# A change to a kernel

A Trainium2 kernel in Tile. Each change is traced through the code before it is run; then its result is given, and at the end why.

## The inputs

From the reference program:

~~~python
D_MODEL = 1024
BATCH = 1
SEQ = 256
DEPTH = 1
MEM_LEN = 256
HEAD_DIM = 64
LRU_WIDTH = D_MODEL // 2
LRU_BLOCKS = 8
LRU_BLOCK_W = LRU_WIDTH // LRU_BLOCKS
CONV_W = 4
LRU_C = 8.0
MOBA_HEADS = 4
MOBA_WIDTH = MOBA_HEADS * HEAD_DIM
MOBA_BLOCK = 256
MOBA_TOPK = 3
Q_CHUNK = 128
MEM_HEADS = 4
MEM_WIDTH = MEM_HEADS * HEAD_DIM
MIX_WIDTH = LRU_WIDTH + MOBA_WIDTH + MEM_WIDTH
IN_WIDTH = 2 * LRU_WIDTH + 3 * MOBA_WIDTH + MEM_WIDTH
D_FF = ((8 * D_MODEL // 3 + 127) // 128) * 128
NORM_EPS = 1e-6
kernel_name = "hymba_rglru_moba_memxattn_macaron"
_drawn_inputs = setup_inputs
def setup_inputs(seed: int = 0) -> dict:
    key = jax.random.key(seed)
    ks = jax.random.split(key, 24)
    def normal(k, shape, scale):
        return jax.random.normal(k, shape, jnp.float32) * scale
    def gain(k, n):
        return 1.0 + 0.02 * jax.random.normal(k, (DEPTH, n), jnp.float32)
    u = jax.random.uniform(ks[12], (DEPTH, LRU_WIDTH), jnp.float32, minval=0.9, maxval=0.999)
    a0 = u ** (1.0 / LRU_C)
    lam = jnp.log(a0) - jnp.log1p(-a0)
    return {
        "x": normal(ks[0], (BATCH, SEQ, D_MODEL), 1.0),
        "mem": normal(ks[1], (BATCH, MEM_LEN, D_MODEL), 1.0),
        "ffn1_norm": gain(ks[2], D_MODEL),
        "ffn1_w_in": normal(ks[3], (DEPTH, D_MODEL, 2 * D_FF), D_MODEL ** -0.5),
        "ffn1_w_out": normal(ks[4], (DEPTH, D_FF, D_MODEL), D_FF ** -0.5),
        "mix_norm": gain(ks[5], D_MODEL),
        "mem_norm": gain(ks[6], D_MODEL),
        "w_in": normal(ks[7], (DEPTH, D_MODEL, IN_WIDTH), D_MODEL ** -0.5),
        "lru_conv_w": normal(ks[8], (DEPTH, CONV_W, LRU_WIDTH), CONV_W ** -0.5),
        "lru_conv_b": normal(ks[9], (DEPTH, LRU_WIDTH), 0.01),
        "lru_a_w": normal(ks[10], (DEPTH, LRU_BLOCKS, LRU_BLOCK_W, LRU_BLOCK_W), LRU_BLOCK_W ** -0.5),
        "lru_a_b": normal(ks[11], (DEPTH, LRU_BLOCKS, LRU_BLOCK_W), 0.01),
        "lru_x_w": normal(ks[13], (DEPTH, LRU_BLOCKS, LRU_BLOCK_W, LRU_BLOCK_W), LRU_BLOCK_W ** -0.5),
        "lru_x_b": normal(ks[14], (DEPTH, LRU_BLOCKS, LRU_BLOCK_W), 0.01),
        "lru_lambda": lam,
        "moba_q_norm": gain(ks[15], HEAD_DIM),
        "moba_k_norm": gain(ks[16], HEAD_DIM),
        "mem_w_kv": normal(ks[17], (DEPTH, D_MODEL, 2 * MEM_WIDTH), D_MODEL ** -0.5),
        "mem_q_norm": gain(ks[18], HEAD_DIM),
        "mem_k_norm": gain(ks[19], HEAD_DIM),
        "w_out": normal(ks[20], (DEPTH, MIX_WIDTH, D_MODEL), MIX_WIDTH ** -0.5),
        "ffn2_norm": gain(ks[21], D_MODEL),
        "ffn2_w_in": normal(ks[22], (DEPTH, D_MODEL, 2 * D_FF), D_MODEL ** -0.5),
        "ffn2_w_out": normal(ks[23], (DEPTH, D_FF, D_MODEL), D_FF ** -0.5),
    }
def setup_inputs(seed=0):
    import zlib
    import numpy as np
    out = dict(_drawn_inputs(seed))
    spreads = {}
    factors = {'ffn1_norm': 6.277,
     'mix_norm': 6.405,
     'mem_norm': 8.0,
     'lru_conv_b': 9.424,
     'lru_a_b': 64.0,
     'lru_x_b': 55.219,
     'moba_q_norm': 8.0,
     'moba_k_norm': 8.0,
     'mem_q_norm': 8.0,
     'mem_k_norm': 8.0,
     'ffn2_norm': 21.656}
    for name, (base, spread) in spreads.items():
        noise = np.random.default_rng([zlib.crc32(name.encode()), seed]).standard_normal(out[name].shape)
        drawn = base * np.exp(spread * noise) if base else spread * noise
        out[name] = __import__('jax').numpy.asarray(drawn.astype(out[name].dtype))
    for name, factor in factors.items():
        out[name] = (out[name] * factor).astype(out[name].dtype)
    return out
~~~

## The kernel

This version passes the check below.

~~~python
from contextlib import ExitStack, contextmanager
import concourse.bass as bass
import concourse.tile as tile
from concourse import mybir
from concourse._compat import with_exitstack
from concourse.masks import make_identity
F32 = mybir.dt.float32
F32R = mybir.dt.float32r
I32 = mybir.dt.int32
AF = mybir.ActivationFunctionType
OP = mybir.AluOpType
AX = mybir.AxisListType
P = 128
D = 1024
SEQ = 256
NT = SEQ // P
KT = D // P
DFF = 2816
FC = 256
NFC = DFF // FC
HD = 64
NH = 4
LRU = 512
CT = LRU // P
EPS = 1e-6
NEG = -1e30
RAW_BUFS = 3
HOOKS = (0, 6, 9)
HL_BUFS = 7
AHEAD = 3
POOL = ((0, 1), (), (), ())
PLAN = dict(mk0=7, mkT0=7, mk1=6, mkT1=5, lxT0=8, lxT1=9, conv0=8, conv1=8, conv2=9, conv3=9, gate_a=10, gate_x=10,
            lru0=13, lru1=14, lru2=15, lru3=15, lru4=18, lru5=19, qkT0=11, qkT1=11, moba_s0=11, moba_s1=11, moba_y=17,
            cT0=15, cT1=15, mem_s0=15, mem_s1=15, mem_y=17, out0=21, out1=21)
WIDE = (0, 0, 0, 0, 0)
ORDER = (0, 2, 1, 3)
GELU_C = 0.7978845608028654
GELU_K = 0.044715
@with_exitstack
def hymba_layer(ctx, tc, x, mem, ffn1_norm, ffn1_w_in, ffn1_w_out, mix_norm, mem_norm, w_in,
                lru_conv_w, lru_conv_b, lru_a_w, lru_a_b, lru_x_w, lru_x_b, lru_lambda,
                moba_q_norm, moba_k_norm, mem_w_kv, mem_q_norm, mem_k_norm, w_out,
                ffn2_norm, ffn2_w_in, ffn2_w_out, out):
    nc = tc.nc
    pool = lambda name, bufs=1, **kw: ctx.enter_context(tc.tile_pool(name=name, bufs=bufs, **kw))
    cst = pool("cst")
    rawp = pool("raw", RAW_BUFS)
    hlp = pool("hl", HL_BUFS)
    resp = pool("res", 4)
    xtp = pool("xt", 1)
    cm = pool("cm", 2)
    big = pool("big", 6)
    sm = pool("sm", 4)
    ps_h = pool("ps_h", 2, space=bass.MemoryType.PSUM)
    ps_t = pool("ps_t", 2, space=bass.MemoryType.PSUM)
    ps_o = pool("ps_o", 4, space=bass.MemoryType.PSUM)
    mm = nc.tensor.matmul
    x2d = x.rearrange("b s d -> (b s) d")
    mem2d = mem.rearrange("b s d -> (b s) d")
    out2d = out.rearrange("b s d -> (b s) d")
    @contextmanager
    def in_order():
        traced = nc.cur_bb.bb.instructions
        at = len(traced)
        yield
        last = {}
        for i in traced[at:]:
            if i.engine in last:
                tc.add_manual_dep(i, last[i.engine], mybir.DependencyInfo(
                    mybir.DependencyClass.NoSync, mybir.DependencyReason.DATA), reason="in_order")
            last[i.engine] = i.name
    now, marks, tasks = [0], {}, []
    def at(name, fn, *args):
        step = marks["kv"] + PLAN[name]
        if step <= now[0]:
            fn(*args)
        else:
            tasks.append((step, fn, args))
    def run_tasks():
        for task in sorted((t for t in tasks if t[0] <= now[0]), key=lambda t: t[0]):
            tasks.remove(task)
            task[1](*task[2])
    class Unit:
        def __init__(self, tiles, loads):
            self.tiles, self.loads, self.raw = tiles, loads, None
        def load(self, part=None):
            if self.raw is None:
                self.raw = rawp.tile([P, 2048], F32, name="raw")
                self.todo = self.loads(self.raw)
            n = len(self.todo) if part is None else part
            for dst, src in self.todo[:n]:
                nc.sync.dma_start(dst, src)
            self.todo = self.todo[n:]
        def halve(self, i, ways=1, pool_ways=()):
            raw = self.raw[:, i * 1024:(i + 1) * 1024]
            hi = hlp.tile([P, 1024], F32R, name="whi")
            lo = hlp.tile([P, 1024], F32R, name="wlo")
            for w in range(ways):
                s = slice(w * 1024 // ways, (w + 1) * 1024 // ways)
                nc.scalar.activation(hi[:, s], raw[:, s], AF.Copy)
                sub = nc.gpsimd.tensor_sub if w in pool_ways else nc.vector.tensor_sub
                sub(lo[:, s], raw[:, s], hi[:, s].bitcast(F32))
                k = self.tiles // 2
                yield hi.rearrange("p (k n) -> p k n", k=k), lo.rearrange("p (k n) -> p k n", k=k)
    def finish(steps):
        for u in steps:
            pass
        return u
    def in_unit(w, c0s, width, k0, single=False):
        wv = w[0].rearrange("(k p) n -> p k n", p=P)
        def loads(raw):
            v = raw.rearrange("p (k s w) -> p k s w", k=4, w=width)
            if single:
                wide = wv.rearrange("p k (s n) -> p k s n", s=len(c0s))[:, :, :, c0s[0]:c0s[0] + width]
                return [(v[:, k], wide[:, k0 + k]) for k in range(4)]
            return [(v[:, :, s], wv[:, k0:k0 + 4, c0:c0 + width]) for s, c0 in enumerate(c0s)]
        return Unit(4, loads)
    def out_unit(w, r0):
        wv = w[0, r0:r0 + 2 * P, :].rearrange("(k p) n -> p k n", p=P)
        return Unit(2, lambda raw: [(raw.rearrange("p (k n) -> p k n", k=2), wv)])
    def split(dh, dl, src):
        nc.scalar.activation(dh, src, AF.Copy)
        nc.vector.tensor_sub(dl, src, dh.bitcast(F32))
    def rsqrt(ss, n, count, out):
        v = sm.tile([P, n], F32, name="var", tag="var")
        nc.gpsimd.tensor_scalar(v, ss, 1.0 / count, EPS, op0=OP.mult, op1=OP.add)
        nc.gpsimd.tensor_tensor(out, v, mhalf[:, :n], op=OP.pow)
    def row_scale(a, name):
        scr = cm.tile([P, D], mybir.dt.bfloat16, name="scr", tag="scr", bufs=1)
        ss = sm.tile([P, 1], F32, name="ss", tag="ss")
        nc.scalar.activation(scr, a, AF.Square, accum_out=ss)
        keep = sm.tile([P, 1], F32, name=name, tag="keep", bufs=16)
        rsqrt(ss, 1, D, keep)
        return keep
    def transposed(a, g, t, pre, src_pool=None):
        return finish(transposed_steps(a, g, t, pre, src_pool))
    def transposed_steps(a, g, t, pre, src_pool=None):
        pl = src_pool or xtp
        h = pl.tile([P, KT, P], F32R, name=f"{pre}h{t}", tag=f"xh{t}" if src_pool is None else "big")
        l = pl.tile([P, KT, P], F32R, name=f"{pre}l{t}", tag=f"xl{t}" if src_pool is None else "big")
        ps, ss = [], []
        for b in range(2):
            p = ps_t.tile([P, 4, P], F32, name="tp", tag="tp")
            ps.append(p)
            for k in range(4):
                nc.tensor.transpose(p[:, k, :], a[:, (4 * b + k) * P:(4 * b + k + 1) * P], ident)
            yield h, l
        for b in range(2):
            s = cm.tile([P, 4, P], F32, name="xg", tag="xg")
            ss.append(s)
            nc.vector.tensor_mul(s, ps[b], g[:, 4 * b:4 * b + 4, None].to_broadcast([P, 4, P]))
            yield h, l
        for b in range(2):
            nc.scalar.activation(h[:, 4 * b:4 * b + 4, :], ss[b], AF.Copy)
            yield h, l
        for b in range(2):
            ks = slice(4 * b, 4 * b + 4)
            nc.vector.tensor_sub(l[:, ks, :], ss[b], h[:, ks, :].bitcast(F32))
            yield h, l
    stream = []
    def project(units, xT, use, wide=False):
        hs = {}
        high, low = ((0, 0),), ((0, 1), (1, 0))
        def part(q):
            def go(u, ts=range(NT), parts=high + low):
                for t in ts:
                    if t not in hs:
                        hs[t] = (ps_o if wide else ps_h).tile([P, 512], F32, name="h", tag="o" if wide else "h")
                    x = xT()[t]
                    for k in range(2):
                        for i, j in parts:
                            mm(hs[t], lhsT=x[i][:, 2 * q + k, :], rhs=u[j][:, k, :],
                               start=q == k == i == j == 0, stop=q == 3 and k == 1 and i == 1)
                    if q == 3:
                        use(t, hs[t])
            return go
        for q in range(4):
            stream.append((units[q // 2], q % 2, part(q)))
    def ffn(xT, rs, w1, w2, first, done, hooks={}):
        st = {}
        def begin():
            st["cx"] = ExitStack()
            st["ff"] = st["cx"].enter_context(tc.tile_pool(name="ff", bufs=2))
            st["rh"], st["rr"] = [], []
            for t in range(NT):
                a = sm.tile([P, 1], F32, name="rh", tag="keep", bufs=16)
                nc.vector.tensor_scalar(a, rs[t], 0.5, None, op0=OP.mult)
                b = sm.tile([P, 1], F32, name="rr", tag="keep", bufs=16)
                nc.vector.tensor_mul(b, a, rs[t])
                st["rh"].append(a)
                st["rr"].append(b)
            st["o"] = [[None, None], [None, None]]
        def use(c):
            def go(t, h):
                if c == 0 and t == 0:
                    begin()
                ff = st["ff"]
                th = ff.tile([P, FC], F32, name="th", tag="th")
                nc.scalar.activation(th, h[:, :FC], AF.Tanh, scale=st["rh"][t])
                s1 = ff.tile([P, FC], F32, name="s1", tag="s1")
                nc.vector.scalar_tensor_tensor(s1, th, 1.0, h[:, :FC], op0=OP.add, op1=OP.mult)
                g = ff.tile([P, FC], F32, name="g", tag="g", bufs=3)
                nc.vector.scalar_tensor_tensor(g, h[:, FC:], st["rr"][t], s1, op0=OP.mult, op1=OP.mult)
                st["g", c, t] = g
                if c == 0 and t == 1:
                    turn(0)
            return go
        def turn(c):
            ff = st["ff"]
            p = ps_t.tile([P, 2, NT, P], F32, name="tp", tag="tp")
            for t in range(NT):
                for k in range(2):
                    nc.tensor.transpose(p[:, k, t, :], st["g", c, t][:, k * P:(k + 1) * P], ident)
            gh = ff.tile([P, 2, NT, P], F32R, name="gh", tag="gh")
            gl = ff.tile([P, 2, NT, P], F32R, name="gl", tag="gl")
            split(gh, gl, p)
            st["gT", c] = gh, gl
        def rows(c, k, t, hfs, u):
            gh, gl = st["gT", c]
            for hf in hfs:
                if c == k == 0:
                    st["o"][t][hf] = ps_o.tile([P, 512], F32, name="o", tag="o")
            for g, parts in ((gh, (0, 1)), (gl, (0,))):
                for hf in hfs:
                    for j in parts:
                        mm(st["o"][t][hf], lhsT=g[:, k, t, :], rhs=u[j][:, 0, hf * 512:(hf + 1) * 512],
                           start=c == k == 0 and g is gh and j == 0, stop=c == NFC - 1 and k == 1 and g is gl)
        def second(c, k):
            def go(u):
                if c < NFC - 1:
                    for t in range(NT):
                        rows(c, k, t, (0, 1), u)
                    if k == (c < NFC - 2):
                        turn(c + 1)
                    if k == 1:
                        hooks.get(c, lambda: None)()
                elif k == 0:
                    st["u"] = u
                else:
                    for t in range(NT):
                        for hf in range(2):
                            rows(c, 0, t, (hf,), st["u"])
                            rows(c, 1, t, (hf,), u)
                        done(t, st["o"][t])
                    st["cx"].close()
            return go
        for c in range(NFC):
            units = [in_unit(w1, (c * FC, DFF + c * FC), FC, k0, first and c == 0) for k0 in (0, 4)]
            project(units, xT, use(c), c == 1)
            if c > 0:
                unit = out_unit(w2, (c - 1) * FC)
                stream.extend((unit, k, second(c - 1, k)) for k in range(2))
        unit = out_unit(w2, (NFC - 1) * FC)
        stream.extend((unit, k, second(NFC - 1, k)) for k in range(2))
    ident = cst.tile([P, P], F32, name="ident")
    make_identity(nc, ident)
    mhalf = cst.tile([P, 2 * NH], F32, name="mhalf")
    nc.gpsimd.memset(mhalf, -0.5)
    gr = cst.tile([KT, P], F32, name="g1r")
    xs, xT, r1 = [], [None, None], [None, None]
    def load_x(t):
        a = resp.tile([P, D], F32, name=f"x{t}", tag="res")
        for q in range(2):
            nc.sync.dma_start(a[:, q * 512:(q + 1) * 512], x2d[t * P:(t + 1) * P, q * 512:(q + 1) * 512])
        xs.append(a)
    def rows_T(rows, n, name):
        p = ps_t.tile([P, n], F32, name="tp", tag="tp")
        nc.tensor.transpose(p, rows, ident[:n, :n])
        c = cst.tile([P, n], F32, name=name)
        nc.vector.tensor_copy(c, p)
        return c
    cols = {}
    def later(fn, *args):
        last = {i.engine: i for i in nc.cur_bb.bb.instructions}
        with ExitStack() as st:
            for e in (mybir.EngineType.SP, mybir.EngineType.Pool):
                st.enter_context(tc.issue_after(last[e]))
            fn(*args)
    def parameters():
        srcs = (("g2", mix_norm.rearrange("o (k p) -> (o k) p", p=P), KT),
                ("gm", mem_norm.rearrange("o (k p) -> (o k) p", p=P), KT),
                ("g3", ffn2_norm.rearrange("o (k p) -> (o k) p", p=P), KT),
                ("lam", lru_lambda.rearrange("o (k p) -> (o k) p", p=P), CT),
                ("cb", lru_conv_b.rearrange("o (k p) -> (o k) p", p=P), CT),
                ("cw", lru_conv_w.rearrange("o j (k p) -> (o j k) p", p=P), 4 * CT),
                ("ba", lru_a_b.rearrange("o (c s) d -> (o c) (s d)", s=2), CT),
                ("bx", lru_x_b.rearrange("o (c s) d -> (o c) (s d)", s=2), CT),
                ("nq", moba_q_norm, 1), ("nk", moba_k_norm, 1), ("nmq", mem_q_norm, 1), ("nmk", mem_k_norm, 1))
        n = sum(s[2] for s in srcs)
        rows = cst.tile([n, P], F32, name="prm")
        at = 0
        for name, src, k in srcs:
            if k > 1:
                nc.sync.dma_start(rows[at:at + k, :], src)
            else:
                for i in range(2):
                    nc.sync.dma_start(rows[at:at + 1, i * HD:(i + 1) * HD], src)
            cols[name] = slice(at, at + k)
            at += k
        pt = rows_T(rows, n, "prmT")
        for name in cols:
            cols[name] = pt[:, cols[name]]
        for name, w in (("wa", lru_a_w), ("wx", lru_x_w)):
            wt = cst.tile([P, CT, P], F32, name=name)
            nc.gpsimd.memset(wt, 0.0)
            for i in range(2):
                nc.sync.dma_start(wt[i * HD:(i + 1) * HD, :, i * HD:(i + 1) * HD],
                                    w[0].rearrange("(c s) i o -> s i c o", s=2)[i])
            cols[name] = wt
        for name in ("ba", "bx"):
            h = cst.tile([P, CT], F32, name=name + "h")
            nc.vector.tensor_scalar(h, cols[name], 0.5, None, op0=OP.mult)
            cols[name + "h"] = h
        for name, q, k in (("gb", "nq", "nk"), ("gc", "nmq", "nmk")):
            h = cst.tile([P, 1], F32, name=name)
            nc.vector.scalar_tensor_tensor(h, cols[q], 0.125, cols[k], op0=OP.mult, op1=OP.mult)
            cols[name] = h
        lam = cols["lam"]
        t0 = cst.tile([P, CT], F32, name="sp0")
        nc.scalar.activation(t0, lam, AF.Abs)
        e0 = cst.tile([P, CT], F32, name="sp1")
        nc.scalar.activation(e0, t0, AF.Exp, scale=-1.0)
        d0 = cst.tile([P, CT], F32, name="sp2")
        nc.vector.tensor_scalar(d0, e0, 2.0, None, op0=OP.add)
        nc.vector.reciprocal(d0, d0)
        y0 = cst.tile([P, CT], F32, name="sp3")
        nc.vector.tensor_mul(y0, e0, d0)
        y2 = cst.tile([P, CT], F32, name="sp4")
        nc.vector.tensor_mul(y2, y0, y0)
        acc = cst.tile([P, CT], F32, name="sp5")
        nc.vector.tensor_scalar(acc, y2, 1.0 / 17, None, op0=OP.mult)
        for m in (15, 13, 11, 9, 7, 5, 3):
            nc.vector.scalar_tensor_tensor(acc, acc, 1.0 / m, y2, op0=OP.add, op1=OP.mult)
        nc.vector.scalar_tensor_tensor(acc, acc, 1.0, y0, op0=OP.add, op1=OP.mult)
        nl = cst.tile([P, CT], F32, name="sp6")
        nc.vector.tensor_scalar(nl, lam, -1.0, 0.0, op0=OP.mult, op1=OP.max)
        sp2 = cst.tile([P, CT], F32, name="sp7")
        nc.vector.scalar_tensor_tensor(sp2, acc, 2.0, nl, op0=OP.mult, op1=OP.add)
        spm4 = cst.tile([P, CT], F32, name="sp8")
        nc.vector.tensor_scalar(spm4, sp2, -4.0, None, op0=OP.mult)
        nc.vector.tensor_scalar(sp2, sp2, 2.0, None, op0=OP.mult)
        cols["sp2"], cols["spm4"] = sp2, spm4
        dist = cm.tile([P, P], F32, name="dist", tag="xg")
        nc.gpsimd.iota(dist, pattern=[[-1, P]], base=0, channel_multiplier=1, allow_small_or_imprecise_dtypes=True)
        b_diag = cst.tile([P, NH, P], F32, name="b_diag")
        b_low = cst.tile([P, NH, P], F32, name="b_low")
        for i, h in enumerate(ORDER):
            slope = 2.0 ** (-8.0 * (h + 1) / NH)
            nc.gpsimd.tensor_scalar(b_low[:, i, :], dist, -slope, -slope * P, op0=OP.mult, op1=OP.add)
            nc.gpsimd.tensor_scalar(b_diag[:, i, :], dist, -slope, None, op0=OP.mult)
            nc.gpsimd.affine_select(out=b_diag[:, i, :], in_=b_diag[:, i, :], compare_op=OP.is_ge, fill=NEG,
                                    base=0, pattern=[[-1, P]], channel_multiplier=1)
        cols["b_diag"], cols["b_low"] = b_diag, b_low
    x1, xT1, r2 = [None, None], [None, None], [None, None]
    def after1(t, o):
        x1[t] = resp.tile([P, D], F32, name=f"xb{t}", tag="res")
        for hf in range(2):
            cs = slice(hf * 512, (hf + 1) * 512)
            nc.vector.scalar_tensor_tensor(x1[t][:, cs], o[hf], 0.5, xs[t][:, cs], op0=OP.mult, op1=OP.add)
        xT1[t] = transposed(x1[t], cols["g2"], t, "b")
        r2[t] = row_scale(x1[t], f"r2_{t}")
    mT, rm = [None, None], [None, None]
    def memory(t):
        a = resp.tile([P, D], F32, name=f"mem{t}", tag="res")
        nc.sync.dma_start(a, mem2d[t * P:(t + 1) * P, :])
        mT[t] = transposed(a, cols["gm"], t, "m", big)
        rm[t] = row_scale(a, f"rm_{t}")
    ffn(lambda: xT, r1, ffn1_w_in, ffn1_w_out, True, after1,
        {HOOKS[0]: lambda: later(parameters), HOOKS[1]: lambda: later(memory, 0), HOOKS[2]: lambda: later(memory, 1)})
    mix = ExitStack()
    L = {}
    def heads_T(name, src, n, dsts):
        wk = L["wk"]
        s3 = src.rearrange("p (h d) -> p h d", d=HD)
        sq = wk.tile([P, n, HD], F32, name="hsq", tag=f"hsq{n}")
        nc.scalar.activation(sq, s3, AF.Square)
        ss = sm.tile([P, n], F32, name="hss", tag="hss")
        nc.vector.tensor_reduce(ss, sq, axis=AX.X, op=OP.add)
        r = sm.tile([P, n], F32, name="hr", tag="hr")
        rsqrt(ss, n, HD, r)
        nc.vector.tensor_mul(sq, s3, r[:, :, None].to_broadcast([P, n, HD]))
        at(name, turn_heads, sq.rearrange("p h d -> p (h d)"), n, dsts)
    def turn_heads(qf, n, dsts):
        p = ps_t.tile([P, n // 2, P], F32, name="tp", tag="tp")
        for j in range(n // 2):
            nc.tensor.transpose(p[:, j, :], qf[:, j * P:(j + 1) * P], ident)
        for i, (dst, gain) in enumerate(dsts):
            if gain is None:
                nc.scalar.activation(dst, p[:, 2 * i:2 * i + 2, :], AF.Copy)
            else:
                nc.scalar.activation(dst, p[:, 2 * i:2 * i + 2, :], AF.Copy, scale=gain[:, 0:1])
    def evac(h, r, name, tag="ev", bufs=3):
        e = L["wk"].tile([P, 512], F32, name=name, tag=tag, bufs=bufs)
        nc.scalar.activation(e, h, AF.Copy, scale=r)
        return e
    def use_kv(t, h):
        if t == 0:
            L["wk"] = mix.enter_context(tc.tile_pool(name="mx", bufs=2))
            L["mkT"] = L["wk"].tile([P, 2, SEQ], F32, name="mkT", tag="mkT", bufs=1)
            L["mv"] = []
        e = evac(h, rm[t], f"mkv{t}", tag="mkv", bufs=2)
        at(f"mk{t}", heads_T, f"mkT{t}", e[:, :256], NH, [(L["mkT"][:, :, t * P:(t + 1) * P], None)])
        L["mv"].append(e[:, 256:])
    marks["kv"] = len(stream)
    project([in_unit(mem_w_kv, (0,), 512, k0) for k0 in (0, 4)], lambda: mT, use_kv, wide=WIDE[0])
    def mix_in(c0, use, wide):
        project([in_unit(w_in, (c0,), 512, k0) for k0 in (0, 4)], lambda: xT1, use, wide=wide)
    def use_x(t, h):
        if t == 0:
            xc = L["xc"] = big.tile([P, CT, 3 + SEQ], F32, name="xc", tag="xc", bufs=1)
            nc.gpsimd.memset(xc[:, :, 0:3], 0.0)
        e = evac(h, r2[t], f"lx{t}")
        at(f"lxT{t}", turn_x, t, e)
    def turn_x(t, e):
        xc = L["xc"]
        p = ps_t.tile([P, CT, P], F32, name="tp", tag="tp")
        for c in range(CT):
            nc.tensor.transpose(p[:, c, :], e[:, c * P:(c + 1) * P], ident)
        nc.scalar.activation(xc[:, :, 3 + t * P:3 + (t + 1) * P], p, AF.Copy)
        if t == 1:
            for c in range(CT):
                at(f"conv{c}", conv, c)
            at("gate_a", gates, "a")
            at("gate_x", gates, "x")
    def conv(c):
        xc, cw, cb = L["xc"], cols["cw"], cols["cb"]
        if c == 0:
            L["xb"] = big.tile([P, CT, SEQ], F32, name="xb", tag="big")
        xb = L["xb"][:, c, :]
        nc.vector.tensor_scalar(xb, xc[:, c, 3:3 + SEQ], cw[:, 3 * CT + c:3 * CT + c + 1], cb[:, c:c + 1],
                                op0=OP.mult, op1=OP.add)
        for j in (2, 1, 0):
            nc.vector.scalar_tensor_tensor(xb, xc[:, c, j:j + SEQ], cw[:, j * CT + c:j * CT + c + 1], xb,
                                           op0=OP.mult, op1=OP.add)
    def gates(name):
        xb = L["xb"]
        if name == "a":
            L["er"] = big.tile([P, CT, SEQ], F32, name="er", tag="big")
        g = L["t" + name] = big.tile([P, CT, SEQ], F32, name="t" + name, tag="big")
        w, b, bh = cols["w" + name], cols["b" + name], cols["b" + name + "h"]
        for half in range(2):
            p = ps_o.tile([P, 2, SEQ], F32, name="gp", tag="o")
            for j in range(2):
                c = 2 * half + j
                mm(p[:, j, :], lhsT=w[:, c, :], rhs=xb[:, c, :], start=True, stop=True)
            for j in range(2):
                c = 2 * half + j
                nc.scalar.activation(g[:, c, :], p[:, j, :], AF.Tanh, scale=0.5, bias=bh[:, c:c + 1])
                if name == "a":
                    nc.vector.tensor_scalar(L["er"][:, c, :], p[:, j, :], b[:, c:c + 1], 0.0, op0=OP.add, op1=OP.min)
        if name == "x":
            for n, fn in enumerate((rate, decay, decay2, drive, drive2, scan)):
                at(f"lru{n}", fn)
    def rate():
        er, ta = L["er"], L["ta"]
        nc.scalar.activation(er, er, AF.Exp)
        nc.scalar.activation(ta, ta, AF.Abs)
        nc.vector.scalar_tensor_tensor(ta, ta, 1.0, er, op0=OP.add, op1=OP.mult)
    def decay():
        ta = L["ta"]
        th = L["th"] = big.tile([P, CT, SEQ], F32, name="lth", tag="big")
        for c in range(CT):
            nc.scalar.activation(th[:, c, :], ta[:, c, :], AF.Tanh, scale=cols["sp2"][:, c:c + 1])
        for c in range(CT):
            nc.scalar.activation(ta[:, c, :], ta[:, c, :], AF.Exp, scale=cols["spm4"][:, c:c + 1])
    def decay2():
        ea, th = L["ta"], L["th"]
        m = L["m"] = big.tile([P, CT, SEQ], F32, name="lm", tag="big")
        nc.vector.tensor_scalar(ea, ea, 1.0, None, op0=OP.add)
        nc.vector.scalar_tensor_tensor(m, th, 1.0, ea, op0=OP.add, op1=OP.mult)
        nc.vector.scalar_tensor_tensor(m, m, 4.0, ea, op0=OP.subtract, op1=OP.mult)
    def drive():
        ea, th, m, tx = L["ta"], L["th"], L["m"], L["tx"]
        nc.vector.tensor_scalar(ea, m, -0.5, -1.0, op0=OP.mult, op1=OP.add)
        nc.scalar.activation(th, th, AF.Sqrt)
        nc.vector.scalar_tensor_tensor(tx, tx, 1.0, L["xb"], op0=OP.add, op1=OP.mult)
    def drive2():
        th, m, tx = L["th"], L["m"], L["tx"]
        nc.vector.scalar_tensor_tensor(m, m, -0.25, th, op0=OP.mult, op1=OP.mult)
        nc.vector.memset(m[:, :, 0:1], 0.5)
        nc.vector.tensor_mul(m, m, tx)
    def scan():
        hl = L["hl"] = L["xc"][:, :, 3:]
        for c in range(CT):
            nc.vector.tensor_tensor_scan(hl[:, c, :], L["ta"][:, c, :], L["m"][:, c, :], 0.0, op0=OP.mult, op1=OP.add)
    mix_in(0, use_x, WIDE[1])
    def softmax_rows(s, w, from_psum):
        nm = sm.tile([P, NH], F32, name="nm", tag="nm")
        sums = sm.tile([P, NH], F32, name="sums", tag="sums")
        if from_psum:
            pr = L["wk"].tile([P, NH, w], F32, name="pr", tag="pr", bufs=3)
            for j in range(2):
                nc.vector.tensor_reduce(nm[:, 2 * j:2 * j + 2], s[j], axis=AX.X, op=OP.max, negate=True)
        else:
            pr = s
            nc.vector.tensor_reduce(nm, s, axis=AX.X, op=OP.max, negate=True)
        for h in range(NH):
            i = s[h // 2][:, h % 2, :] if from_psum else s[:, h, :]
            nc.scalar.activation(pr[:, h, :], i, AF.Exp, bias=nm[:, h:h + 1], accum_out=sums[:, h:h + 1])
        rs = sm.tile([P, NH], F32, name="rsum", tag="rsum", bufs=8)
        nc.vector.reciprocal(rs, sums)
        return pr, rs
    def moba_scores(t):
        w = (t + 1) * P
        pr = L["wk"].tile([P, NH, w], F32, name="pr", tag="pr", bufs=3)
        for i in range(2):
            s = ps_o.tile([P, 2, w], F32, name="s", tag="o")
            rows = slice(i * HD, (i + 1) * HD)
            for j in range(2):
                mm(s[:, j, :], lhsT=L["qT"][rows, j, t * P:(t + 1) * P], rhs=L["kT"][rows, j, :w], start=True, stop=True)
            hs = slice(2 * i, 2 * i + 2)
            if t:
                nc.vector.tensor_add(pr[:, hs, :P], s[:, :, :P], cols["b_low"][:, hs, :])
            nc.vector.tensor_add(pr[:, hs, t * P:], s[:, :, t * P:], cols["b_diag"][:, hs, :])
        L["pb"].append(softmax_rows(pr, w, False))
    def mem_scores(t):
        ss = []
        for i in range(2):
            s = ps_o.tile([P, 2, SEQ], F32, name="s", tag="o")
            rows = slice(i * HD, (i + 1) * HD)
            for j in range(2):
                mm(s[:, j, :], lhsT=L["cT"][rows, j, t * P:(t + 1) * P], rhs=L["mkT"][rows, j, :], start=True, stop=True)
            ss.append(s)
        L["pc"].append(softmax_rows(ss, SEQ, True))
    def attend(pr, v, causal, name):
        pr, v = L[pr], L[v]
        wk = L["wk"]
        ys = [ps_o.tile([P, NH, HD], F32, name="y", tag="o") for _ in range(NT)]
        for x in range(NH):
            h = ORDER[x]
            p = ps_t.tile([P, NT, NT, P], F32, name="tp", tag="tp")
            for t in range(NT):
                for k in range(t + 1 if causal else NT):
                    nc.tensor.transpose(p[:, t, k, :], pr[t][0][:, x, k * P:(k + 1) * P], ident)
            pT = wk.tile([P, NT, NT, P], F32, name="pT", tag="pT")
            if causal:
                nc.scalar.activation(pT[:, 0, 0, :], p[:, 0, 0, :], AF.Copy)
                nc.scalar.activation(pT[:, 1], p[:, 1], AF.Copy)
            else:
                nc.scalar.activation(pT, p, AF.Copy)
            for t in range(NT):
                n = t + 1 if causal else NT
                for k in range(n):
                    mm(ys[t][:, x, :], lhsT=pT[:, t, k, :], rhs=v[k][:, h * HD:(h + 1) * HD], start=k == 0, stop=k == n - 1)
        yy = big.tile([P, 2, 2, SEQ], F32R, name=name, tag="big")
        yh, yl = yy[:, 0], yy[:, 1]
        p = ps_t.tile([P, 2, SEQ], F32, name="tp", tag="tp")
        for t in range(NT):
            y = wk.tile([P, 2, 2, HD], F32, name="yn", tag=f"hsq{NH}")
            nc.vector.tensor_mul(y.rearrange("p j i d -> p i j d"), ys[t].rearrange("p (i j) d -> p i j d", i=2),
                                 pr[t][1].rearrange("p (i j) -> p i j", i=2)[:, :, :, None].to_broadcast([P, 2, 2, HD]))
            for j in range(2):
                nc.tensor.transpose(p[:, j, t * P:(t + 1) * P], y[:, j].rearrange("p i d -> p (i d)"), ident)
        split(yh, yl, p)
        L[name] = yh, yl
    def use_qk(t, h):
        if t == 0:
            L["qT"] = L["wk"].tile([P, 2, SEQ], F32, name="qT", tag="qT", bufs=1)
            L["kT"] = L["wk"].tile([P, 2, SEQ], F32, name="kT", tag="kT", bufs=1)
            L["pb"] = []
        e = evac(h, r2[t], f"qk{t}")
        ts_ = slice(t * P, (t + 1) * P)
        heads_T(f"qkT{t}", e, 2 * NH, [(L["qT"][:, :, ts_], cols["gb"]), (L["kT"][:, :, ts_], None)])
        at(f"moba_s{t}", moba_scores, t)
    mix_in(2 * LRU, use_qk, WIDE[2])
    def use_vc(t, h):
        if t == 0:
            L["cT"] = L["wk"].tile([P, 2, SEQ], F32, name="cT", tag="cT", bufs=1)
            L["v"], L["pc"] = [], []
        e = evac(h, r2[t], f"vc{t}", tag="vc", bufs=2)
        L["v"].append(e[:, :256])
        heads_T(f"cT{t}", e[:, 256:], NH, [(L["cT"][:, :, t * P:(t + 1) * P], cols["gc"])])
        at(f"mem_s{t}", mem_scores, t)
        if t == 1:
            at("moba_y", attend, "pb", "v", True, "yb")
            at("mem_y", attend, "pc", "mv", False, "yc")
    mix_in(2 * LRU + 512, use_vc, WIDE[3])
    def use_g(t, h):
        wk = L["wk"]
        if t == 0:
            L["gy"] = []
        e = evac(h, r2[t], f"lg{t}", tag="lg", bufs=2)
        sq = wk.tile([P, LRU], F32, name="gsq", tag="ev", bufs=3)
        nc.scalar.activation(sq, h, AF.Square, scale=r2[t])
        nc.vector.scalar_tensor_tensor(sq, sq, 1.0 / GELU_K, e, op0=OP.add, op1=OP.mult)
        nc.scalar.activation(sq, sq, AF.Tanh, scale=GELU_C * GELU_K)
        nc.vector.scalar_tensor_tensor(e, sq, 1.0, e, op0=OP.add, op1=OP.mult)
        L["gy"].append(e)
        if t == 1:
            at("out0", lru_out, 0)
            at("out1", lru_out, 1)
    def lru_out(t):
        if t == 0:
            L["ya"] = [big.tile([P, CT, SEQ], F32R, name=f"ya{i}", tag="big") for i in range(2)]
        ts_ = slice(t * P, (t + 1) * P)
        p = ps_t.tile([P, CT, P], F32, name="tp", tag="tp")
        for c in range(CT):
            nc.tensor.transpose(p[:, c, :], L["gy"][t][:, c * P:(c + 1) * P], ident)
        ya = L["wk"].tile([P, CT, P], F32, name="ya", tag="ev", bufs=3)
        nc.vector.scalar_tensor_tensor(ya, p, 0.5, L["hl"][:, :, ts_], op0=OP.mult, op1=OP.mult)
        split(L["ya"][0][:, :, ts_], L["ya"][1][:, :, ts_], ya)
    mix_in(LRU, use_g, WIDE[4])
    x2, xT2, r3 = [None, None], [None, None], [None, None]
    def out_rows(y, k, t, hfs, u, first, last):
        for i, parts in ((0, (0, 1)), (1, (0,))):
            for hf in hfs:
                for j in parts:
                    mm(L["o"][t][hf], lhsT=y[i][:, k, t * P:(t + 1) * P], rhs=u[j][:, 0, hf * 512:(hf + 1) * 512],
                       start=first and i == j == 0, stop=last and i == 1)
    def out_att(name, k, first):
        def go(u):
            if first and k == 0:
                L["o"] = [[ps_o.tile([P, 512], F32, name="o", tag="o") for _ in range(2)] for _ in range(NT)]
            for t in range(NT):
                out_rows(L[name], k, t, (0, 1), u, first and k == 0, False)
        return go
    held = []
    def out_lru(k):
        def go(u):
            held.append(u)
            if k < 3:
                return
            for t in range(NT):
                x2[t] = resp.tile([P, D], F32, name=f"xd{t}", tag="res")
                for hf in range(2):
                    for i in range(4):
                        out_rows(L["ya"], i, t, (hf,), held[i], False, i == 3)
                    cs = slice(hf * 512, (hf + 1) * 512)
                    nc.vector.tensor_add(x2[t][:, cs], L["o"][t][hf], x1[t][:, cs])
                xT2[t] = transposed(x2[t], cols["g3"], t, "c")
                r3[t] = row_scale(x2[t], f"r3_{t}")
            mix.close()
        return go
    for r0, fns in ((512, [out_att("yb", k, True) for k in range(2)]), (768, [out_att("yc", k, False) for k in range(2)]),
                    (0, [out_lru(0), out_lru(1)]), (256, [out_lru(2), out_lru(3)])):
        unit = out_unit(w_out, r0)
        stream.extend((unit, k, fn) for k, fn in enumerate(fns))
    def after2(t, o):
        for hf in range(2):
            y = big.tile([P, 512], F32, name="fin", tag="big")
            cs = slice(hf * 512, (hf + 1) * 512)
            nc.vector.scalar_tensor_tensor(y, o[hf], 0.5, x2[t][:, cs], op0=OP.mult, op1=OP.add)
            nc.sync.dma_start(out2d[t * P:(t + 1) * P, cs], y)
    ffn(lambda: xT2, r3, ffn2_w_in, ffn2_w_out, False, after2)
    order = []
    for u, _, _ in stream:
        if u not in order:
            order.append(u)
    loaded = [0]
    def load_ahead(i):
        done = order.index(stream[i][0]) if i < len(stream) else len(order)
        while loaded[0] < min(len(order), done + RAW_BUFS):
            order[loaded[0]].load()
            loaded[0] += 1
    def start():
        load_x(0)
        nc.sync.dma_start(gr, ffn1_norm.rearrange("o (k p) -> (o k) p", p=P))
        order[0].load(2)
        load_x(1)
        order[0].load()
        order[1].load()
        loaded[0] = 2
        load_ahead(0)
        step = lambda g, n: [next(g) for _ in range(n)][-1]
        halves = [stream[i][0].halve(stream[i][1], 2, POOL[i]) for i in range(4)]
        go = [stream[i][2] for i in range(4)]
        early = cst.tile([P, 1], F32, name="early")
        nc.vector.memset(early, 0.0)
        nc.scalar.activation(early, early, AF.Tanh)
        g1 = rows_T(gr, KT, "g1")
        x0 = transposed_steps(xs[0], g1, 0, "a")
        x1_ = transposed_steps(xs[1], g1, 1, "a")
        us = [step(halves[0], 2)]
        xT[0] = step(x0, 5)
        go[0](us[0], (0,), ((0, 0),))
        step(x0, 3)
        step(x1_, 2)
        go[0](us[0], (0,), ((0, 1), (1, 0)))
        us.append(step(halves[1], 2))
        xT[1] = step(x1_, 2)
        go[1](us[1], (0,))
        step(x1_, 4)
        go[0](us[0], (1,))
        go[1](us[1], (1,))
        for i in (2, 3):
            us.append(step(halves[i], 2))
        go[2](us[2])
        for t in range(NT):
            r1[t] = row_scale(xs[t], f"r1_{t}")
        go[3](us[3])
        return us
    with in_order():
        ready = start()
    for i, (_, _, consume) in enumerate(stream):
        while len(ready) < min(len(stream), i + 1 + AHEAD):
            u, half, _ = stream[len(ready)]
            ready.append(finish(u.halve(half)))
            load_ahead(len(ready))
        now[0] = i
        if i > 3:
            consume(ready[i])
        run_tasks()
        ready[i] = None
_INS = ["x", "mem", "ffn1_norm", "ffn1_w_in", "ffn1_w_out", "mix_norm", "mem_norm", "w_in",
        "lru_conv_w", "lru_conv_b", "lru_a_w", "lru_a_b", "lru_x_w", "lru_x_b", "lru_lambda",
        "moba_q_norm", "moba_k_norm", "mem_w_kv", "mem_q_norm", "mem_k_norm", "w_out",
        "ffn2_norm", "ffn2_w_in", "ffn2_w_out"]
_OUT = ((1, SEQ, D), "float32")
def kernel(**inputs):
    import numpy as np
    import concourse.bacc as bacc
    from concourse.bass_utils import run_bass_kernel_spmd
    nc = bacc.Bacc("TRN2", target_bir_lowering=False, num_devices=1)
    arrays, args = {}, []
    for name in _INS:
        a = np.ascontiguousarray(inputs[name])
        arrays[f"in_{name}"] = a
        args.append(nc.dram_tensor(f"in_{name}", a.shape, mybir.dt.from_np(a.dtype), kind="ExternalInput").ap())
    o = nc.dram_tensor("out_0", _OUT[0], mybir.dt.from_np(np.dtype(_OUT[1])), kind="ExternalOutput").ap()
    with tile.TileContext(nc) as tc:
        hymba_layer(tc, *args, o)
    r = run_bass_kernel_spmd(nc, [arrays], core_ids=[0])
    return r.results[0]["out_0"]
~~~

## The check

Each version is built for the chip and then run in the instruction-level simulator with its race detector on. The run must end, and the outputs must be finite and agree with the reference within bounds. A version can fail by a data race, a semaphore race, a deadlock, NaN or inf, wrong values, a read of memory that it has not written, or a refusal by the build. The simulator fills memory that was never written with NaN and refuses most reads of bytes that still belong to an earlier tile. Tile gives a tile its slot at its first write; tiles of one tag take their slots in the order in which the code first writes them, while other ready work may be reordered; a deadlock over slots is found when the kernel is built.

## Change 1, to the kernel above

~~~diff
--- before.py
+++ after.py
@@ -30,8 +30,8 @@
 AHEAD = 3
 POOL = ((0, 1), (), (), ())
 PLAN = dict(mk0=7, mkT0=7, mk1=6, mkT1=5, lxT0=8, lxT1=9, conv0=8, conv1=8, conv2=9, conv3=9, gate_a=10, gate_x=10,
-            lru0=13, lru1=14, lru2=15, lru3=15, lru4=18, lru5=19, qkT0=11, qkT1=11, moba_s0=11, moba_s1=11, moba_y=17,
-            cT0=15, cT1=15, mem_s0=15, mem_s1=15, mem_y=17, out0=21, out1=21)
+            lru0=12, lru1=13, lru2=14, lru3=15, lru4=16, lru5=18, qkT0=13, qkT1=13, moba_s0=13, moba_s1=14, moba_y=18,
+            cT0=18, cT1=18, mem_s0=19, mem_s1=20, mem_y=23, out0=21, out1=21)
 WIDE = (0, 0, 0, 0, 0)
 ORDER = (0, 2, 1, 3)
 GELU_C = 0.7978845608028654
@@ -615,24 +615,30 @@
                 out_rows(L[name], k, t, (0, 1), u, first and k == 0, False)
         return go
     held = []
-    def out_lru(k):
+    def out_first(k):
+        def go(u):
+            for t in range(NT):
+                out_rows(L["ya"], k, t, (0, 1), u, False, False)
+        return go
+    def out_last(k):
         def go(u):
             held.append(u)
             if k < 3:
                 return
+            parts = [("ya", 2), ("ya", 3), ("yc", 0), ("yc", 1)]
             for t in range(NT):
                 x2[t] = resp.tile([P, D], F32, name=f"xd{t}", tag="res")
                 for hf in range(2):
-                    for i in range(4):
-                        out_rows(L["ya"], i, t, (hf,), held[i], False, i == 3)
+                    for i, (y, n) in enumerate(parts):
+                        out_rows(L[y], n, t, (hf,), held[i], False, i == 3)
                     cs = slice(hf * 512, (hf + 1) * 512)
                     nc.vector.tensor_add(x2[t][:, cs], L["o"][t][hf], x1[t][:, cs])
                 xT2[t] = transposed(x2[t], cols["g3"], t, "c")
                 r3[t] = row_scale(x2[t], f"r3_{t}")
             mix.close()
         return go
-    for r0, fns in ((512, [out_att("yb", k, True) for k in range(2)]), (768, [out_att("yc", k, False) for k in range(2)]),
-                    (0, [out_lru(0), out_lru(1)]), (256, [out_lru(2), out_lru(3)])):
+    for r0, fns in ((512, [out_att("yb", k, True) for k in range(2)]), (0, [out_first(0), out_first(1)]),
+                    (256, [out_last(0), out_last(1)]), (768, [out_last(2), out_last(3)])):
         unit = out_unit(w_out, r0)
         stream.extend((unit, k, fn) for k, fn in enumerate(fns))
     def after2(t, o):
~~~

### Trace

1. The diff, hunk by hunk.
   - `PLAN`: the steps of `lru0..2`, `lru4`, `lru5`, `qkT0/1`, `moba_s0/1`, `moba_y`, `cT0/1`, `mem_s0/1` and `mem_y` change. Buffers touched through them are `ps_o` tag `o`, `ps_t` tag `tp`, `big` tag `big`, and the `mx` tags `hsq4`, `hsq8`, `pr` and `pT`.
   - `out_lru` becomes `out_first` (consumes `L["ya"]` at once) and `out_last` (holds four halves, then reads `ya` 2 and 3 and `yc` 0 and 1). Accumulators `L["o"]` are touched, tag `o`.
   - The stream tuple: the order of `w_out` units becomes rows 512, 0, 256, 768, in place of 512, 768, 0, 256.

2. Stream positions. One `ffn` gives 4 entries for c=0, 6 for each of c=1..10, and 2 more, so 66 in all. Hence `marks["kv"]` is 66. Relative to it: kv 0–3, x 4–7, qk 8–11, vc 12–15, g 16–19, output units 20–27. Each `use` runs at q==3, so at relative 3, 7, 11, 15 and 19. The main loop calls `consume(ready[i])` first and `run_tasks()` after it.

3. The weight rows against the y rows. The concatenation has LRU rows 0–511, MoBA 512–767, memory 768–1023. Position 22 takes rows 0–127 with `ya` 0, 23 rows 128–255 with `ya` 1, 24 and 25 rows 256–511 with `ya` 2 and 3, 26 and 27 rows 768–1023 with `yc` 0 and 1. `held` fills in that same order and `parts` matches it. The pairing is right.

4. Accumulation flags. `first` is true only for `yb`, k=0, where `start=first and i == j == 0` holds for one matmul per accumulator. All later calls pass False, and `last` is `i == 3` in `parts`. Each accumulator is a whole 2 KiB bank, so no other group's start clears its bits.

5. Does `L["ya"]` exist at 22? `out0=21, out1=21` run after the consume at 21; `lru_out(0)` creates `ya0` and `ya1` and both halves of columns are filled before 22. It reads `L["hl"]`, which `scan` sets at 18. Present.

6. The LRU tasks. `gates("x")` at 10 enqueues lru0..lru5, at 12, 13, 14, 15, 16 and 18. Their order is unchanged: `rate`, `decay`, `decay2`, `drive`, `drive2`, `scan`. Each reads what the preceding ones put in `L`.

7. qk. At 11 `use_qk` runs `heads_T` for t=0 and t=1 and so enqueues `qkT0` (13), `moba_s0` (13), `qkT1` (13), `moba_s1` (14). `hsq8` holds two live tiles, and the pool has `bufs=2`. The sort in `run_tasks` is stable, so at 13 `qkT0` precedes `moba_s0`, which needs only `kT[..., :128]` and `qT` of t=0. `moba_s1` at 14 follows `qkT1`. The order holds.

8. vc. At 15 `heads_T` writes two `hsq4` tiles, which live until `cT0` and `cT1` at 18. At 18 the list order is `lru5`, `cT0`, `cT1`, `moba_y`. `attend` writes its `yn` tiles in `hsq4` after both turns have read the earlier ones, so the two slots suffice. The `mkT` uses of this tag ended at 7.

9. `big`, six slots: `xb`, `er`, `ta`, `tx`, `lth`, `lm`, after the four memory tiles are read at kv. `yb` at 18 reuses a slot whose last access is earlier (`er` ends in `rate`). `ya0`, `ya1` at 21 take those after it (`xb` ends in `drive`), and `yc` follows. No access of an old tile stands behind the new one's need.

10. `ps_o`, tag `o`, `ps_o = pool("ps_o", 4, ...)`. All 8 banks are spoken for: `ps_h` 2, `ps_t` 2, `ps_o` 4. Uses up to 19: gates at 10 (four tiles in turn), moba scores at 13 and 14, `ys` of `moba_y` at 18 (two tiles), `mem_s0` at 19 (two tiles). `mem_s0` runs after `use_g`; `cT` of t=0 is ready at 18. All these are read by short chains and released.

11. Position 20. The consume is `out_att("yb", 0, True)`, which does `L["o"] = [[ps_o.tile([P, 512], F32, name="o", tag="o") for _ in range(2)] for _ in range(NT)]` and writes all four in the loops t=0,1 and hf=0,1. Four live tiles fill all four slots. Then `run_tasks()` at 20 runs `mem_s1` (`mem_s1=20`), which calls `s = ps_o.tile([P, 2, SEQ], F32, name="s", tag="o")` twice and writes it by `mm`.

12. Can those two tiles get slots? Tiles of one tag are first written in code order, so the two `s` tiles come after the four accumulators and need one of them released. When is one released? The last access of `L["o"][t][hf]` is `nc.vector.tensor_add(x2[t][:, cs], L["o"][t][hf], x1[t][:, cs])` in `out_last` at 27. That add follows matmuls into the same accumulator whose lhsT is `L["yc"]`. `L["yc"]` comes from `attend("pc", "mv", False, "yc")` at 23, which transposes `pr[t][0]` for t=0 and t=1; the entry for t=1 is made by `mem_s1` out of the `s` tiles. So `s` waits for the accumulator, the accumulator for `yc`, `yc` for `s`. The circle is closed.

13. Might reordering open it? Other ready work may move, but a tag's first writes keep their code order, so `s` cannot take a slot before the accumulators. In the version before, `mem_s0/1=15` and `mem_y=17` ended every other use of the tag before 20, which is what kept the order open.

14. `mem_y=23` repeats the fault: `ys = [ps_o.tile(...) ...]` needs two more `o` slots while the accumulators live. This alone would also lock, since `yc` is its result.

15. The other places, briefly. `hl`: `held` retains halves for 24–27 as the old `out_lru` did, 4 held of 7 with `AHEAD` 3, and nothing is fetched past it earlier than before. `pr` with bufs=3: the moba tiles end at 18, before `mem_s0` at 19. `L["pc"]` holds two entries before 23. Shapes and operands are those of existing code, on the same engines.

16. Weighed: pairing, flags and the names are sound. The slot circle on `ps_o` is certain on every schedule and is found at the build, before any value is computed. The forecast is a deadlock over PSUM slots, first met at `mem_s1`.

Verdict before the run: it deadlocks (chance of passing: 2 in 100).

### Result

The version deadlocked.

~~~text
DeadlockException: Deadlock detected!
Tile s_2503 (needed by I-2504, InstMatmult from kernel.py::522) is waiting for a slot of tag 'o' of pool 'ps_o' (bufs=4); all of that tag's slots are held by o_2487, o_2488, o_2489, o_2490.
Tile tp_2615 (needed by I-2616, InstMatmult from kernel.py::534) is waiting for a slot of tag 'tp' (without tag= or offset=, a tile's tag is its name) of pool 'ps_t' (bufs=2); all of that tag's slots are held by tp_2593, tp_2604.
Tile whi_2816 (needed by I-2818, InstActivation from kernel.py::100) is waiting for a slot of tag 'whi' (without tag= or offset=, a tile's tag is its name) of pool 'hl' (bufs=7); all of that tag's slots are held by whi_2575, whi_2649, whi_2656, whi_2660, whi_2667, whi_2780, whi_2800.
Tile raw_2820 (needed by I-2821, InstDMACopy from kernel.py::92) is waiting for a slot of tag 'raw' (without tag= or offset=, a tile's tag is its name) of pool 'raw' (bufs=3); all of that tag's slots are held by raw_2653, raw_2664, raw_2784.
If the tiles on a line above must be live at the same time, raise bufs= for their tag or give some of them another tag.
  line 726, in kernel: with tile.TileContext(nc) as tc:
~~~

## Trying a fix

Steps 11 and 12 found this: `s_2503` is the `mem_s1` score tile, and `o_2487` to `o_2490` are the four accumulators filling `ps_o`. Step 14's `mem_y=23` is the same slip. Both tasks must trace before position 20.

~~~diff
--- before.py
+++ after.py
@@ -32,5 +32,5 @@
 PLAN = dict(mk0=7, mkT0=7, mk1=6, mkT1=5, lxT0=8, lxT1=9, conv0=8, conv1=8, conv2=9, conv3=9, gate_a=10, gate_x=10,
             lru0=12, lru1=13, lru2=14, lru3=15, lru4=16, lru5=18, qkT0=13, qkT1=13, moba_s0=13, moba_s1=14, moba_y=18,
-            cT0=18, cT1=18, mem_s0=19, mem_s1=20, mem_y=23, out0=21, out1=21)
+            cT0=18, cT1=18, mem_s0=19, mem_s1=19, mem_y=19, out0=21, out1=21)
 WIDE = (0, 0, 0, 0, 0)
 ORDER = (0, 2, 1, 3)
~~~

At 19 the stable sort gives `mem_s0`, `mem_s1`, `mem_y`, so every short use of tag `o` precedes the accumulators first written at 20. `yc` now enters `big` before `ya0` and `ya1`; with `yb` that is four live tiles of six, the LRU tiles having ended with `scan` at 18. `pr` needs two of three slots after `moba_y`. The regrouped output units have not yet been run to values, which leaves a small risk. Chance of passing: 92 in 100.

The patched version passed the check.

The run confirms that the patched order builds and passes the check; it was not run on a chip. The patch cures the fault, giving up the later place of `mem_s1` and `mem_y` among the output units.

"must trace before position 20" is too strong: tag `h` of `ps_h`, idle from 20 to 27, is another place by the code. "every short use of tag `o`" omits `use(c), c == 1` in the second `ffn`, after the release.

## Why change 1 failed

The deciding rule is the one stated with the check: tiles of one tag are first written in code order, so a later tile cannot overtake the accumulators. A tile whose result the accumulators need before their last read therefore has to be written before them, find a slot of the tag that they leave free, or take another tag. Before the change `mem_s0=15, mem_s1=15` and `mem_y=17` put the first writes of the `s` and `ys` tiles ahead of position 20.

On a chip. The build stops while the instructions are being ordered, so no program exists and nothing reaches a chip.

The trace in hindsight. Steps 11 and 12 decided it and hold. Step 1's list of buffers is incomplete: the moved tasks also touch `qT`, `kT`, `cT`, `xc` and tags of `sm`. Step 13's "every other use of the tag" is too wide, since the second `ffn` writes tag `o` again after position 27. The recount agrees: 4 + 10 × 6 + 2 = 66 entries, output units at 20 to 27, 2 + 2 + 4 = 8 banks, and at 27 four held halves plus three ahead make 7.

The message confirms the holders and the waiting matmul, and bears out step 13: reordering freed no slot. Step 14's second fault, `ys` at 23, is absent from the patched version, which traces `mem_y` at 19; that fault by itself was not run.

To carry over. When a schedule change moves work past the point where long-lived tiles fill every slot of a tag, list each later first write in that tag and check whether the release of those tiles depends on it.
